# A change to a kernel

A Trainium2 kernel in Tile. Each change is traced through the code before it is run; then its result is given, and at the end why.

## The inputs

From the reference program:

~~~python
D_MODEL = 1024
BATCH = 1
SEQ = 256
DEPTH = 2
HEAD_DIM = 64
GDN_WIDTH = 3 * D_MODEL // 8
CONV_WIDTH = D_MODEL // 4
FOX_WIDTH = D_MODEL - GDN_WIDTH - CONV_WIDTH
MIX_WIDTH = GDN_WIDTH + CONV_WIDTH + FOX_WIDTH
GDN_HEADS = GDN_WIDTH // HEAD_DIM
FOX_HEADS = FOX_WIDTH // HEAD_DIM
GDN_SHORT_CONV = 4
GDN_CHUNK = 64
CONV_KERNEL = 31
FOX_BLOCK = 128
FFN_DENSE = ((8 * D_MODEL // 3 + 127) // 128) * 128
N_EXPERTS = 8
TOP_K = 2
FFN_EXPERT = 7 * D_MODEL // 2
MOE_BLOCK = 128
N_DENSE = (DEPTH + 1) // 2
N_MOE = DEPTH // 2
DEEPNORM_ALPHA = (2 * DEPTH) ** 0.25
DEEPNORM_BETA = (8 * DEPTH) ** -0.25
LN_EPS = 1e-5
NORM_EPS = 1e-6
IN_SIZES = (GDN_WIDTH, GDN_WIDTH, GDN_WIDTH, GDN_HEADS, GDN_HEADS, GDN_WIDTH,
            2 * CONV_WIDTH,
            FOX_WIDTH, FOX_WIDTH, FOX_WIDTH, FOX_HEADS)
IN_COLS = sum(IN_SIZES)
DEPTH_2 = 1
CHUNK = 64
Q_BLOCK = 128
A_HEADS = 8
A_HEAD_DIM = 64
A_WIDTH = A_HEADS * A_HEAD_DIM
IDX_HEADS = 4
IDX_DIM = 64
TOPK_MAX = 256
def setup_inputs(seed=0):
    out = dict(first_inputs(seed))
    for name, value in second_inputs(seed + 1).items():
        if name != "x":
            out[name + "_2"] = value
    return out
def setup_inputs(seed=0):
    import zlib
    import numpy as np
    out = dict(_drawn_inputs(seed))
    spreads = {}
    factors = {'gdn_norm_w': 3.026,
     'cnv_dw_b': 3.656,
     'cnv_ln_g': 3.473,
     'cnv_ln_b': 7.7,
     'ffn1_norm_2': 4.639,
     'mix_norm_2': 3.427,
     'a_q_gain_2': 8.0,
     'a_k_gain_2': 8.0,
     'ssm_lambda_re_2': 64.0,
     'ssm_lambda_im_2': 27.8,
     'ssm_log_dt_2': 30.232,
     'ssm_b_re_2': 39.816,
     'ssm_b_im_2': 40.448,
     'ssm_c_re_2': 40.36,
     'ssm_c_im_2': 39.4,
     'mem_norm_2': 8.0,
     'm_q_gain_2': 8.0,
     'm_k_gain_2': 8.0,
     'ffn2_norm_2': 7.118,
     'final_norm_2': 7.762,
     'rel_bias_2': 4.414}
    for name, (base, spread) in spreads.items():
        noise = np.random.default_rng([zlib.crc32(name.encode()), seed]).standard_normal(out[name].shape)
        drawn = base * np.exp(spread * noise) if base else spread * noise
        out[name] = jnp.asarray(drawn.astype(out[name].dtype))
    for name, factor in factors.items():
        out[name] = (out[name] * factor).astype(out[name].dtype)
    return out
~~~

## The kernel

This version passes the check below. Parts that the changes do not touch are left out, as marked.

~~~python
import math
from contextlib import ExitStack, contextmanager
import numpy as np
import concourse.bass as bass
import concourse.tile as tile
from concourse import mybir
F32 = mybir.dt.float32
F32R = mybir.dt.float32r
BF16 = mybir.dt.bfloat16
I32 = mybir.dt.int32
U32 = mybir.dt.uint32
AF = mybir.ActivationFunctionType
# ... lines 13 to 15 left out
P = 128
D = 1024
KC = D // P
# ... lines 19 to 23 left out
NE = 8
CONSTS = [("ident", 128), ("tri", 128), ("tri64", 128), ("one64", 128), ("mcaus", 128), ("iota", 128), ("strict", 128),
          ("anti", 128), ("one16", 128), ("id64", 64), ("mcaus64", 64), ("mstrict64", 64), ("low32", 32), ("id16", 16),
          ("in16", 4), ("even16", 2), ("even32", 2)]
def make_consts():
    i = np.arange(P)
    r, c = i[:, None], i[None, :]
    same = (r // 64) == (c // 64)
    out = {}
    out["ident"] = (r == c)
# ... lines 34 to 80 left out
class Net:
    def __init__(self, ctx, tc, A, dbg=None):
# ... lines 83 to 87 left out
        self.raw = E(tc.tile_pool(name="raw", bufs=4))
# ... lines 89 to 98 left out
        self.ident = self.C["ident"]
# ... lines 100 to 106 left out
        nc.vector.tensor_copy(self.identb, self.ident)
# ... lines 108 to 111 left out
        nc.vector.tensor_copy(self.pair.rearrange("k p (o d) -> k (p o) d", o=2), self.ident[:18, 0:6, None].to_broadcast([18, 6, 64]))
        self.unit = {}
        for n, v in (("m8", -8.0),):
            self.unit[n] = self.cp.tile([18, 18], F32R, name=f"unit_{n}")
            nc.vector.tensor_scalar(self.unit[n], self.ident[:18, :18], v, None, op0=ALU.mult)
# ... lines 117 to 131 left out
    def weights(self, src, n=2048):
        nc = self.nc
        raw = self.extra.pop(0) if self.extra else self.raw.tile([P, 2048], F32, name="raw")
        nc.sync.dma_start(raw[:, :n], src)
        parts = []
        for o in range(0, n, 1024):
            m = min(1024, n - o)
            wh = self.wp.tile([P, 1024], F32R, name="wh")
            nc.scalar.activation(wh[:, :m], raw[:, o:o + m], AF.Copy)
# ... lines 141 to 151 left out
        with self.tc.tile_pool(name="ps", bufs=1, space=bass.MemoryType.PSUM) as pool:
            self.pp, self.tags = pool, tags
            yield
    def ps(self, tag, name):
        return self.pp.tile([P, 512], F32, name=f"{tag}_{name}", tag=tag, bufs=self.tags[tag])
# ... lines 157 to 168 left out
    def proj_a(self, src, xT, tiles=2):
        xh, xl = xT
        parts = self.weights(src, 1024 * tiles)
        ps = self.ps("a", "pA").rearrange("p (t n) -> p t n", t=2)
# ... lines 173 to 178 left out
    def proj_b(self, src, xT, cols=256, nk=8):
        xh, xl = xT
        ps = self.ps("a", "pB").rearrange("p (t n) -> p t n", t=2)
# ... lines 182 to 193 left out
    def proj_s(self, tag, src, xT, cols, sb):
# ... lines 195 to 197 left out
        ps = self.ps("a", "pS")
        for k in range(8):
            self.mm3(ps[:cols, :T], wh[:, k, :], wl[:, k, :], xh[:, k, :], xl[:, k, :], k == 0, k == 7)
        self.nc.scalar.activation(sb, ps[:cols, :T], AF.Copy)
        ps = self.ps(tag, "pSt").rearrange("p (t n) -> p t n", t=2)
        for t in range(2):
            self.nc.tensor.transpose(ps[:, t, :cols], sb[:, t * P:t * P + P], self.ident[:cols, :cols])
        return ps[:, :, :cols]
    def split_t(self, tag, x, hl, kcs, gains=None, src0=0):
# ... lines 207 to 210 left out
        for b in range(0, len(kcs), step):
            sub = kcs[b:b + step]
            ps = self.ps(tag, "tr").rearrange("p (k t n) -> p k t n", k=2, t=2)
            for i, kc in enumerate(sub):
                for t in range(2):
                    o = (src0 + kc - kcs[0]) * P
                    nc.tensor.transpose(ps[:, i, t, :], x[:, t, o:o + P], self.ident)
            if gains is None:
                k0, n = sub[0], len(sub)
                src = ps[:, :n].rearrange("p k t n -> p k (t n)")
                nc.scalar.activation(hi[:, k0:k0 + n, :], src, AF.Copy)
                nc.vector.tensor_tensor(lo[:, k0:k0 + n, :], src, hi[:, k0:k0 + n, :].bitcast(F32), op=ALU.subtract)
            else:
                for i, kc in enumerate(sub):
                    src = ps[:, i].rearrange("p t n -> p (t n)")
                    g = gains[:, kc:kc + 1]
                    nc.scalar.activation(hi[:, kc, :], src, AF.Copy, scale=g)
                    nc.vector.scalar_tensor_tensor(lo[:, kc, :], src, g, hi[:, kc, :].bitcast(F32),
                                                   op0=ALU.mult, op1=ALU.subtract)
    def new_xT(self):
        return (self.ap.tile([P, 8, T], F32R, name="xTh"), self.ap.tile([P, 8, T], F32R, name="xTl"))
    def load_rows(self, t, name, r0, n):
        src = self.A[name]
        self.nc.gpsimd.dma_start(t[:, :n, :], bass.AP(tensor=src.tensor, offset=src.offset + r0 * D,
                                                     ap=[[0, P], [D, n], [1, D]]))
# ... lines 236 to 241 left out
        S = self.nc.scalar
        S.activation(t, src, AF.Exp, scale=-1.0)
        S.activation(t, t, AF.Ln, bias=self.bias(1.0))
        return S.activation(t, t, AF.Exp, scale=-1.0)
    def table(self, name, after=None):
# ... lines 247 to 251 left out
    def ffn(self, fp, s1, s3, s2, xT, evac, spare=iter(())):
# ... lines 253 to 255 left out
        def up(j):
# ... lines 257 to 263 left out
            nc.scalar.activation(hh, s, AF.Copy)
# ... lines 265 to 288 left out
    def mixer1(self, l, x, xT):
        nc, A, ident = self.nc, self.A, self.ident
        V, S, PE = nc.vector, nc.scalar, nc.tensor
# ... lines 292 to 294 left out
        def mm(out, lhsT, rhs, start=True, stop=True, **kw):
            PE.matmul(out, lhsT, rhs, start=bool(start), stop=bool(stop), skip_group_check=True, **kw)
# ... lines 297 to 301 left out
        ps = self.proj_s("g", wS[l], xT, 18, mp.tile([18, T], F32, name="projs", tag="rowf"))
# ... lines 303 to 306 left out
        S.activation(ay, ay, AF.Exp, scale=-1.0)
# ... lines 308 to 320 left out
        ps = self.ps("g", "cum").rearrange("p (t n) -> p t n", t=2)
# ... lines 322 to 332 left out
        rows = mp.tile([18, 2, T], F32R, name="rowsT")
        ps = self.ps("g", "rows")
        for t in range(2):
            PE.transpose(ps[:18, t * P:t * P + P], cum[:, t, 0:18], ident)
        S.activation(rowf, ps[:18, :T], AF.Copy)
        S.activation(rows[:, 0, :], ps[:18, :T], AF.Copy)
        V.tensor_tensor(rows[:, 1, :], rowf, rows[:, 0, :].bitcast(F32), op=ALU.subtract)
# ... lines 340 to 348 left out
        def conv4(out, ps, ct):
            w = cw[:, ct * 4:ct * 4 + 4]
            S.activation(out, ps, AF.Copy, scale=w[:, 3:4])
# ... lines 352 to 364 left out
        def decays(p):
            ps = self.ps("g", "eg")
            for i in range(2):
                mm(ps[:, :T], self.pair[:, p, :], rows[:, i, :], start=not i, stop=i)
            S.activation(EG[:, p, :], ps[:, :T], AF.Exp)
            for h in (2 * p, 2 * p + 1):
                pd = self.ps("g", "dec")[:, :T].rearrange("p (a t n) -> p a t n", a=2, t=2)
                for c in range(2):
                    for a in range(2):
                        row = 6 * a + h
                        mm(pd[half[c], a], ident[:18, row:row + 1].to_broadcast([18, 64]), rowv[:, :, half[c]],
# ... lines 376 to 380 left out
        def pair_front(p):
# ... lines 382 to 410 left out
            for i in range(2):
# ... lines 412 to 416 left out
                S.activation(lb[:, 4 * p + 2 * i:4 * p + 2 * i + 2].rearrange("p i r c -> p (i r c)"), pl, AF.Copy)
# ... lines 418 to 429 left out
        def invert32(p):
# ... lines 431 to 452 left out
            for q in (0, 64):
# ... lines 454 to 456 left out
                S.activation(x5[hi], px[hi], AF.Copy)
            yield
            pu = self.ps("g", "u64")[:, :P].rearrange("p (i n) -> p i n", i=4)
            for q in (0, 64):
# ... lines 461 to 463 left out
                S.activation(tu[lo, :, 32:64], pu[lo], AF.Copy)
            yield
        def token_k(p):
            kbg[p], kd[p] = (mp.tile([P, 2, P], F32, name=f"{n}{p}") for n in ("kbg", "kd"))
            ps = self.ps("g", "ktok")
            for t in range(2):
                PE.transpose(ps[:, t * P:t * P + P], kqs[p][:, 0, t * P:t * P + P], ident)
# ... lines 471 to 475 left out
        def value(ps, c):
# ... lines 477 to 482 left out
            for t in range(2):
                PE.transpose(ps[:, t * P:t * P + P], v[:, t * P:t * P + P], ident)
# ... lines 485 to 493 left out
        def solve(p):
# ... lines 495 to 505 left out
            S.activation(ut[:, :, p * P:p * P + P], pu[:, :T].rearrange("p (t n) -> p t n", t=2), AF.Copy)
            for c in range(2):
                S.activation(wT[:, p, :].rearrange("p (t n) -> p t n", t=2)[:, :, half[c]],
                             pw[c][:, :P].rearrange("p (t n) -> p t n", t=2), AF.Copy)
# ... lines 510 to 515 left out
        def spare(c):
            names = TILES_A[2 * c:2 * c + 2]
            ps = self.proj_a(wA[l, c][:, :1024 * len(names)], xT, tiles=len(names))
            for i, n in enumerate(names):
                if n[0] == "v":
                    value(ps[:, i, :], int(n[1]))
                else:
                    S.activation({"b": glu[:, 0:2], "a": glu[:, 2:4], "f": foxqk[:, 0:3], "g": foxqk[:, 3:6]}[n[0]][:, int(n[1]), :],
                                 ps[:, i, :], AF.Copy)
# ... lines 525 to 535 left out
        def fox():
# ... lines 537 to 540 left out
            S.activation(fv[:, :, 0:256], ps, AF.Copy)
            yield
            ps = self.proj_b(wB[l, 1], xT)
            S.activation(fv[:, :, 256:384], ps[:, :, 0:128], AF.Copy)
            S.activation(gate[:, :, 0:128], ps[:, :, 128:256], AF.Copy)
            yield
            for t in range(2):
# ... lines 548 to 550 left out
                pr = mp.tile([P, 6, T], F32, name="fp")
                for hs in ((0, 2), (1, 3), (4,), (5,)):
                    pl = self.ps("f", "fl").rearrange("p (i n) -> p i n", i=2)
                    for i, h in enumerate(hs):
                        for a in range(2):
                            mm(pl[:, i, :], self.unit["m8"][:, 12 + h:13 + h].to_broadcast([18, P]), rows[:, a, :],
# ... lines 557 to 570 left out
                for h0 in (0, 2, 4):
                    pt = self.ps("f", "fpt").rearrange("p (h s n) -> p h s n", h=2, s=2)
                    for i in range(2):
                        for tt in range(t + 1):
                            PE.transpose(pt[:, i, tt, :], pr[:, h0 + i, tt * P:tt * P + P], ident)
                    pT[h0] = mp.tile([P, 2, 2, P], F32, name="fpT", bufs=3)
                    S.activation(pT[h0][:, :, :t + 1, :], pt[:, :, :t + 1, :], AF.Copy)
# ... lines 578 to 595 left out
        def scan():
# ... lines 597 to 601 left out
            for j in range(4):
# ... lines 603 to 631 left out
                S.activation(o_sb[r, t, :], po[r, :384], AF.Copy)
# ... lines 633 to 671 left out
        def gates():
            gsg = late[3]
            ps = self.proj_b(wB[l, 2], xT)
            S.activation(gate[:, :, 128:384], ps, AF.Copy)
# ... lines 676 to 683 left out
        for c in range(2):
            g = msc[:, 3 + c:4 + c]
            S.activation(mT[0][:, 3 + c, :], cv[:, c, :], AF.Copy, scale=g)
# ... lines 687 to 711 left out
    def layer_norm_T(self, tag, r, st, rows, n=4, silu=False):
# ... lines 713 to 719 left out
        xT = self.new_xT()
        for h in range(2):
            s = slice(h * 512, h * 512 + 512)
            for t in range(2):
                nc.vector.scalar_tensor_tensor(r[:, t, s], r[:, t, s], mv[:, t, 0:1], rows[:, 0, s], op0=ALU.subtract, op1=ALU.mult)
                nc.vector.scalar_tensor_tensor(r[:, t, s], r[:, t, s], rs[:, t:t + 1], rows[:, 1, s], op0=ALU.mult, op1=ALU.add)
            self.split_t(tag, r, xT, range(4 * h, 4 * h + 4), src0=4 * h)
        return xT
    def layer_norm_x(self, r, st, rows):
        nc = self.nc
        mv, rs = self.ap.tile([P, 2, 2], F32, name="bnmv"), self.ap.tile([P, 2], F32, name="bnrs")
        self.table(LOGEXP, nc.scalar.activation(rs, st[:, :, 0, 0], AF.Copy))
# ... lines 732 to 734 left out
        for t in range(2):
            nc.vector.scalar_tensor_tensor(r[:, t, :], r[:, t, :], mv[:, t, 0:1], rows[:, 0, :], op0=ALU.subtract, op1=ALU.mult)
            nc.vector.scalar_tensor_tensor(r[:, t, :], r[:, t, :], rs[:, t:t + 1], rows[:, 1, :], op0=ALU.mult, op1=ALU.add)
        return r
    def to_T(self, tag, x):
        xT = self.new_xT()
# ... lines 741 to 744 left out
        r, st = x, self.new_stats()
        def evac(t, h, ps):
            s = slice(h * 512, h * 512 + 512)
            nc.vector.scalar_tensor_tensor(r[:, t, s], x[:, t, s], ALPHA, ps, op0=ALU.mult, op1=ALU.add)
            nc.vector.bn_stats(out=st[:, t, h, :], in_=r[:, t, s])
        self.ffn(fp, lambda j: A["ffn_w1"][j], lambda j: A["ffn_w3"][j], lambda j: A["ffn_w2"][j], xT, evac, spare)
        return r, st
    def moe(self, fp, x, xT):
        nc, A, ident = self.nc, self.A, self.ident
        V, S, PE = nc.vector, nc.scalar, nc.tensor
        ps = self.proj_s("t", A["router"], xT, NE, fp.tile([NE, T], F32, name="projs"))
        lg = fp.tile([P, 2, NE], F32, name="lg")
        V.tensor_copy(lg, ps)
        sel, gt = fp.tile([P, 2, NE], F32, name="sel"), fp.tile([P, 2, NE], F32, name="gt")
        iota = self.C["iota"]
        m8, f8, o2 = fp.tile([P, 2, 8], F32, name="m8"), fp.tile([P, 2, 2], F32, name="f8"), fp.tile([P, 2, 2, NE], F32, name="oh8")
        i8 = fp.tile([P, 2, 8], U32, name="i8")
        for t in range(2):
            V.max(out=m8[:, t, :], in_=lg[:, t, :])
            V.max_index(out=i8[:, t, :], in_max=m8[:, t, :], in_values=lg[:, t, :])
        V.tensor_copy(f8, i8[:, :, 0:2])
        V.tensor_tensor(o2, iota[:, None, None, :NE].to_broadcast([P, 2, 2, NE]), f8[:, :, :, None].to_broadcast([P, 2, 2, NE]), op=ALU.is_equal)
        V.tensor_tensor(sel, o2[:, :, 0], o2[:, :, 1], op=ALU.add)
        ps = self.ps("t", "pos").rearrange("p (t n) -> p t n", t=2)
        for t in range(2):
            if t:
                PE.matmul(ps[:, t, :NE], self.ones, sel[:, 0, :], start=True, stop=False, skip_group_check=True)
            PE.matmul(ps[:, t, :NE], self.C["strict"], sel[:, t, :], start=not t, stop=True, skip_group_check=True)
        pos = fp.tile([P, 2, NE], F32, name="pos")
        V.scalar_tensor_tensor(pos, ps[:, :, :NE], 1.0, sel, op0=ALU.add, op1=ALU.mult)
        V.tensor_scalar(pos, pos, -1.0, None, op0=ALU.add)
        xh, xl = fp.tile([P, 2, D], F32R, name="xtokh"), fp.tile([P, 2, D], F32R, name="xtokl")
        for t in range(2):
            S.activation(xh[:, t, :], x[:, t, :], AF.Copy)
            V.tensor_tensor(xl[:, t, :], x[:, t, :], xh[:, t, :].bitcast(F32), op=ALU.subtract)
        oh = fp.tile([P, 2, NE, P], F32R, name="oh")
        for e in range(NE):
            for t in range(2):
                V.tensor_scalar(oh[:, t, e, :], iota, pos[:, t, e:e + 1], None, op0=ALU.is_equal)
        def gather(e):
            g = (fp.tile([P, 8, 2 * P], F32R, name="xeh", bufs=2), fp.tile([P, 8, 2 * P], F32R, name="xel", bufs=2))
            for k in range(8):
                pg = self.ps("t", "gat").rearrange("p (a n) -> p a n", a=2)
                for a, src in enumerate((xh, xl)):
                    for t in range(2):
                        PE.matmul(pg[:, a, :], src[:, t, k * P:k * P + P], oh[:, t, e:e + 2, :],
                                  start=t == 0, stop=t == 1, skip_group_check=True)
                S.activation(g[0][:, k, :], pg[:, 0, :], AF.Copy)
                self.last = V.tensor_copy(g[1][:, k, :], pg[:, 1, :])
            return g
        def up(e, b, xe):
            o = slice((e % 2) * P, (e % 2) * P + P)
            pp = []
            for nm in ("moe_w1", "moe_w3"):
                ps = self.ps("a", "up")
                k0 = 0
                for c in range(2):
                    for wh, wl in self.weights(A[nm][e, b, c]):
                        for k in range(2):
                            s = slice(k * 512, k * 512 + 512)
                            self.mm3(ps, xe[0][:, k0, o], xe[1][:, k0, o], wh[:, s], wl[:, s], k0 == 0, k0 == 7)
                            k0 += 1
                pp.append(ps)
            s = fp.tile([P, 512], F32, name="mos", bufs=2)
            self.last = S.activation(s, pp[0], AF.Silu)
            V.tensor_tensor(s, s, pp[1], op=ALU.mult)
            return s
        def down(e, b, s, py):
            pt = self.ps("t", "hT")
            for i in range(4):
                PE.transpose(pt[:, i * P:i * P + P], s[:, i * P:i * P + P], ident)
            hh, hl = fp.tile([P, 4, P], F32R, name="moh", bufs=2), fp.tile([P, 4, P], F32R, name="mol", bufs=2)
            ptv = pt.rearrange("p (k n) -> p k n", k=4)
            S.activation(hh, ptv, AF.Copy)
            V.tensor_tensor(hl, ptv, hh.bitcast(F32), op=ALU.subtract)
            k = 0
            for c in range(2):
                for wh, wl in self.weights(A["moe_w2"][e, 2 * b + c]):
                    for h in range(2):
                        hs = slice(h * 512, h * 512 + 512)
# ... lines 825 to 831 stand in the diff
                V.tensor_tensor(yl[:, hs], py[h], yh[:, hs].bitcast(F32), op=ALU.subtract)
            for t in range(2):
                for h in range(2):
                    hs = slice(h * 512, h * 512 + 512)
                    pc = self.ps("t", "comb")
# ... lines 837 to 843 stand in the diff
        for e in range(0, NE, 2):
            pt = self.ps("t", "ohT").rearrange("p (e t n) -> p e t n", e=2, t=2)
            for i in range(2):
                for t in range(2):
                    PE.transpose(pt[:, i, t, :], ohf[:, t, e + i, :], ident)
            S.activation(ohT[:, e:e + 2], pt, AF.Copy)
        g = fp.tile([P, 4, 2], F32, name="g")
        V.tensor_tensor(g[:, 0], m8[:, :, 1], m8[:, :, 0], op=ALU.subtract)
        self.table(SILU, S.activation(g[:, 1], g[:, 0], AF.Exp))
        V.tensor_scalar(g[:, 2], g[:, 1], 1.0, None, op0=ALU.add)
        V.reciprocal(g[:, 2], g[:, 2])
        V.tensor_tensor(g[:, 3], g[:, 1], g[:, 2], op=ALU.mult)
        for t in range(2):
            V.tensor_scalar(gt[:, t, :], o2[:, t, 0], g[:, 2, t:t + 1], None, op0=ALU.mult)
            V.scalar_tensor_tensor(gt[:, t, :], o2[:, t, 1], g[:, 3, t:t + 1], gt[:, t, :], op0=ALU.mult, op1=ALU.add)
        acc = x
        with self.tc.issue_after(self.last.ins):
            V.tensor_scalar(acc, x, ALPHA, None, op0=ALU.mult)
        for e in range(NE):
            py = None
            for b in range(7):
                if (e, b) == (0, 1):
                    self.extra = early
                s = up(e, b, xe)
                if prev is not None:
                    down(*prev)
                    if prev[1] == 6:
                        combine(prev[0], prev[3])
                if b == 0:
                    py = [self.ps("y", "y0"), self.ps("y", "y1")]
                prev = (e, b, s, py)
            if e % 2 and e + 1 < NE:
                xe = gather(e + 1)
        down(*prev)
        combine(prev[0], prev[3])
        pc = self.ps("t", "cnt")
        for t in range(2):
            PE.matmul(pc[:, :NE], self.ones, sel[:, t, :], start=t == 0, stop=t == 1)
        mxf, mxi = fp.tile([P, 1], F32, name="mxf"), fp.tile([P, 1], I32, name="mxi")
        V.tensor_reduce(mxf, pc[:, :NE], axis=AX.X, op=ALU.max)
        V.tensor_copy(mxi, mxf)
        most = nc.values_load(mxi[0:1, 0:1], min_val=0, max_val=T)
        with self.tc.If(most > P):
            ecur = fp.tile([P, 1], F32, name="ecur")
            V.memset(ecur, 0.0)
            with self.tc.For_i(0, NE, 1) as e:
                one = fp.tile([P, 2, NE], F32, name="one")
                V.tensor_scalar(one[:, 0, :], iota[:, :NE], ecur, None, op0=ALU.is_equal)
                V.tensor_scalar(ecur, ecur, 1.0, None, op0=ALU.add)
                pe, ge = fp.tile([P, 2], F32, name="pe"), fp.tile([P, 2], F32, name="ge")
                for dst, src in ((pe, pos), (ge, gt)):
                    for t in range(2):
                        V.tensor_tensor(one[:, 1, :], one[:, 0, :], src[:, t, :], op=ALU.mult)
                        V.tensor_reduce(dst[:, t:t + 1], one[:, 1, :], axis=AX.X, op=ALU.add)
                V.tensor_scalar(pe, pe, -float(P), None, op0=ALU.add)
                o2, oT2 = fp.tile([P, 2, P], F32, name="o2", tag="xel", bufs=2), fp.tile([P, 2, P], F32, name="oT2", tag="xel", bufs=2)
                pt, pg = self.ps("t", "o2"), self.ps("t", "g2")
                for t in range(2):
                    V.tensor_scalar(o2[:, t, :], iota, pe[:, t:t + 1], None, op0=ALU.is_equal)
                    PE.transpose(pt[:, t * P:t * P + P], o2[:, t, :], ident)
                    PE.matmul(pg[:, 0:1], o2[:, t, :], ge[:, t:t + 1], start=t == 0, stop=t == 1)
                V.tensor_copy(oT2, pt[:, :T].rearrange("p (t n) -> p t n", t=2))
                g2 = fp.tile([P, 1], F32, name="g2")
                V.tensor_copy(g2, pg[:, 0:1])
                x2 = fp.tile([P, 8, P], F32, name="x2", tag="xeh", bufs=2)
                for k in range(8):
                    pg = self.ps("t", "g2")
                    for i in range(4):
# ... lines 912 to 918 stand in the diff
                        ps = self.ps("a", "up2")
                        for c in range(2):
                            w = self.raw.tile([P, 2048], F32, name="raw")
                            nc.sync.dma_start(w, A[nm][bass.ds(e, 1), b, c].rearrange("o p n -> (o p) n"))
                            for k in range(4):
                                PE.matmul(ps, x2[:, 4 * c + k, :], w[:, k * 512:k * 512 + 512], start=c + k == 0, stop=c + k == 4)
                        pp.append(ps)
                    s2 = fp.tile([P, 512], F32, name="mos", bufs=2)
                    S.activation(s2, pp[0], AF.Silu)
                    V.tensor_tensor(s2, s2, pp[1], op=ALU.mult)
                    pt = self.ps("t", "hT2")
                    for i in range(4):
                        PE.transpose(pt[:, i * P:i * P + P], s2[:, i * P:i * P + P], ident)
                    h2 = fp.tile([P, 4, P], F32, name="h2", tag="moh", bufs=2)
                    V.tensor_copy(h2, pt.rearrange("p (k n) -> p k n", k=4))
                    for c in range(2):
                        w = self.raw.tile([P, 2048], F32, name="raw")
                        nc.sync.dma_start(w, A["moe_w2"][bass.ds(e, 1), 2 * b + c].rearrange("o p n -> (o p) n"))
                        for h in range(2):
                            py = self.ps("a", "y2")
                            hs = slice(h * 512, h * 512 + 512)
                            for k in range(2):
                                PE.matmul(py, h2[:, 2 * c + k, :], w[:, k * 1024 + h * 512:k * 1024 + h * 512 + 512], start=k == 0, stop=k == 1)
                            if b + c == 0:
                                V.tensor_scalar(y2[:, hs], py, g2, None, op0=ALU.mult)
                            else:
                                V.scalar_tensor_tensor(y2[:, hs], py, g2, y2[:, hs], op0=ALU.mult, op1=ALU.add)
                for t in range(2):
                    for h in range(2):
                        hs = slice(h * 512, h * 512 + 512)
                        py = self.ps("a", "y2")
                        PE.matmul(py, oT2[:, t, :], y2[:, hs], start=True, stop=True)
                        V.tensor_tensor(acc[:, t, hs], acc[:, t, hs], py, op=ALU.add)
        return acc
    def rms_T(self, tag, tp, x, gains, silu=False):
        nc = self.nc
        ss = tp.tile([P, 2], F32, name="rmss", bufs=2)
        xn = tp.tile([P, 2, D], F32, name="rmsx")
        for t in range(2):
            nc.scalar.activation(xn[:, t, :], x[:, t, :], AF.Square, accum_out=ss[:, t:t + 1])
        last = self.rsqrt(ss, ss, 1.0 / D, 1e-6)
        if silu:
            self.table(SILU, last)
        for t in range(2):
            nc.vector.tensor_scalar(xn[:, t, :], x[:, t, :], ss[:, t:t + 1], None, op0=ALU.mult)
        xT = self.new_xT()
        self.split_t(tag, xn, xT, range(8), gains=gains)
        return xT
    def ffn2(self, fp, i, x, final=None):
        A, nc = self.A, self.nc
        xT = self.rms_T("a", fp, x, self.col2(f"f{i}n"), silu=True)
        r = x
        def evac(t, h, ps):
            s = slice(h * 512, h * 512 + 512)
            nc.vector.scalar_tensor_tensor(r[:, t, s], ps, 0.5, x[:, t, s], op0=ALU.mult, op1=ALU.add)
        w, o = A[f"ffn{i}_in"], A[f"ffn{i}_out"]
        self.ffn(fp, lambda j: w[j], lambda j: w[11 + j], lambda j: o[j], xT, evac)
        return r
    def norm_heads(self, tp, ps, n, gain, out, tag="g"):
        nc = self.nc
        w = n * T
        pv = ps.rearrange("p c t -> p (c t)")
        sq = tp.tile([P, 512], F32, name="nhsq", bufs=2)
        last = nc.scalar.activation(sq[:, :w], pv, AF.Square)
        if tag == "a":
            self.table(LOGEXP, last)
        p2 = self.ps(tag, "nh")
        nc.tensor.matmul(p2[:, :w], self.C["one64"], sq[:, :w], start=True, stop=True)
        self.rsqrt(sq[:, :w], p2[:, :w], 1.0 / 64, 1e-6)
        nc.vector.scalar_tensor_tensor(out, pv, gain, sq[:, :w], op0=ALU.mult, op1=ALU.mult)
    def discretize(self):
        nc, A = self.nc, self.A
        V, S = nc.vector, nc.scalar
        self.p2 = self.cp.tile([P, N2], F32, name="p2")
        nc.gpsimd.dma_start(self.p2, A["pcol2"])
        c2 = self.col2
        self.mag = self.cp.tile([P, 8], F32, name="mag")
        def sm(name):
            return self.cp.tile([P, 8], F32, name=name)
        lr, li = c2("lre"), c2("lim")
# ... lines 999 to 1033 left out
    def prepare2(self, tp):
        nc, A, ident = self.nc, self.A, self.ident
        V, S, PE = nc.vector, nc.scalar, nc.tensor
# ... lines 1037 to 1042 left out
        mem, xn = tp.tile([P, 2, D], F32, name="mem"), tp.tile([P, D], F32, name="memsq")
        nc.gpsimd.dma_start(mem, A["mem"])
        ss = tp.tile([P, 2], F32, name="memss")
# ... lines 1046 to 1048 left out
        self.rsqrt(ss, ss, 1.0 / D, 1e-6)
# ... lines 1050 to 1052 left out
        mT = tuple(tp.tile([P, 8, T], F32R, name=f"memT{i}") for i in range(2))
# ... lines 1054 to 1056 left out
        ps = self.proj_a(A["mem_k"], mT)
        self.norm_heads(tp, ps, 2, c2("mkg"), self.mkT.rearrange("p c t -> p (c t)"), "a")
        yield
        ps = self.proj_b(A["mem_v"], mT)
        S.activation(self.mv, ps, AF.Copy)
        yield
        rb, bk = tp.tile([32, 8], F32, name="rb"), tp.tile([32, 512], F32, name="bk")
        nc.gpsimd.dma_start(rb, A["rel_bias"])
        nc.gpsimd.dma_start(bk, A["buckets"])
        ps = self.ps("a", "bv")
        PE.matmul(ps[:8, :], rb, bk, start=True, stop=True)
        bv = tp.tile([8, 512], F32, name="bv")
# ... lines 1069 to 1077 left out
        bb = tp.tile([P, 2, 8, 2, 16], F32, name="bb")
        V.memset(bb, 0.0)
        V.memset(self.cT, 0.0)
        t3, t4 = tp.tile([P, 8, 16], F32, name="t3s"), tp.tile([P, 8, 16], F32, name="t4s")
# ... lines 1082 to 1087 left out
        for i in range(2):
            for hf in range(2):
                ps = self.ps("a", "bbT")
                PE.transpose(ps[:, :P], bb[:, i, 4 * hf:4 * hf + 4].rearrange("p s g c -> p (s g c)"), ident)
# ... lines 1092 to 1098 left out
        tb = tp.tile([P, 2, 8, T], F32, name="tb")
# ... lines 1100 to 1104 left out
        e1, e2 = tp.tile([P, 8, P], F32, name="e1"), tp.tile([P, 8, P], F32, name="e2")
# ... lines 1106 to 1124 left out
    def mixer2(self, x):
        nc, A, ident = self.nc, self.A, self.ident
        V, S, PE = nc.vector, nc.scalar, nc.tensor
        mp, c2 = self.mp, self.col2
        xT = self.rms_T("g", mp, x, c2("mxn"))
        wA = A["w2_in_a"]
        half = (slice(0, 64), slice(64, 128))
        def mm(out, lhsT, rhs, start=True, stop=True, **kw):
            PE.matmul(out, lhsT, rhs, start=bool(start), stop=bool(stop), skip_group_check=True, **kw)
# ... lines 1134 to 1139 left out
        ps = self.proj_a(wA[2], xT)
        S.activation(us, ps, AF.Copy)
        ps = self.proj_a(wA[0], xT)
        S.activation(ki, ps[:, 0, :], AF.Copy)
        self.norm_heads(mp, ps[:, 1:2, :], 1, c2("akg"), ka)
        ps = self.proj_a(wA[1], xT)
        S.activation(qi, ps, AF.Copy)
        ps = self.proj_s("g", A["w2_in_s"], xT, 68, mp.tile([68, T], F32, name="projs"))
# ... lines 1148 to 1225 left out
        def split(tags, src, n):
            hl = tuple(mp.tile([P, n, T], F32R, name=f"{t}s", tag=t) for t in tags)
            S.activation(hl[0], src, AF.Copy)
            V.tensor_tensor(hl[1], src, hl[0].bitcast(F32), op=ALU.subtract)
            return hl
        def softmax(out, lgt, nh, scale):
# ... lines 1232 to 1238 left out
            for h in range(nh):
                last = S.activation(out[:, h, :], out[:, h, :], AF.Copy, scale=sx[:, 2, h:h + 1])
            return last
        om = mp.tile([P, 2, T], F32, name="om")
        def memory(t):
# ... lines 1244 to 1254 left out
            for o in range(2):
                pt = self.ps("g", "mpt")
                for i in range(2):
                    for m in range(2):
                        PE.transpose(pt[:, (2 * i + m) * P:(2 * i + m) * P + P], lgt[:, 2 * i + o, m * P:m * P + P], ident)
                pT = mp.tile([P, 4, P], F32, name="mpT", bufs=2)
                S.activation(pT, pt.rearrange("p (i n) -> p i n", i=4), AF.Copy)
# ... lines 1262 to 1268 left out
        def attend(t):
# ... lines 1270 to 1287 left out
            for m in range(t + 1):
                for h in range(0, 8, 4):
                    pt = self.ps("g", "apt").rearrange("p (h n) -> p h n", h=4)
                    for i in range(4):
                        PE.transpose(pt[:, i, :], bt[:, h + i, m * P:m * P + P], ident)
                    S.activation(pT[:, m, h:h + 4, :], pt, AF.Copy)
# ... lines 1294 to 1299 left out
            self.last2 = S.activation(oT[0][:, :, ts], pv, AF.Copy)
            V.tensor_tensor(oT[1][:, :, ts], pv, oT[0][:, :, ts].bitcast(F32), op=ALU.subtract)
            yield
        G = [mp.tile([P, 2, D], F32, name=f"gate{b}") for b in range(3)]
        def gates():
            for b in (2, 1, 0):
                for c in range(4):
                    ps = self.proj_b(A["w2_in_g"][4 * b + c], xT)
                    S.activation(G[b][:, :, c * 256:c * 256 + 256], ps, AF.Copy)
# ... lines 1309 to 1378 left out
    def finish(self, tp, x, out):
        nc = self.nc
        rows = tp.tile([P, 2, D], F32, name="rows")
        self.load_rows(rows, "fin", 0, 1)
        ss = tp.tile([P, 2], F32, name="rmss", bufs=2)
        y = tp.tile([P, 2, D], F32, name="rmsx")
        for t in range(2):
            nc.scalar.activation(y[:, t, :], x[:, t, :], AF.Square, accum_out=ss[:, t:t + 1])
            self.rsqrt(ss[:, t:t + 1], ss[:, t:t + 1], 1.0 / D, 1e-6)
            nc.vector.scalar_tensor_tensor(y[:, t, :], x[:, t, :], ss[:, t:t + 1], rows[:, 0, :], op0=ALU.mult, op1=ALU.mult)
# ... lines 1389 to 1413 left out
def pack_first(I):
    out = {"consts": make_consts()}
    w = I["w_in"]
    a = np.concatenate([w[:, :, W_IN_A], zeros(2, D, 128)], 2)
    out["w_in_a"] = pack_a(a)
    out["w_in_b"] = pack_b(w[:, :, W_IN_B])
    out["w_in_s"] = pack_b(w[:, :, W_IN_S], 18)[:, 0]
    out["w_out"] = pack_b(I["w_out"])
    cols = {}
    for l in range(2):
        cw = I["gdn_conv_w"][l]
        cw = np.concatenate([cw[:, 384:768], cw[:, 0:384], cw[:, 768:]], 1)
        rowp = np.concatenate([I["gdn_dt_bias"][l], zeros(6), I["fox_f_bias"][l], I["gdn_a_log"][l]])
        cols[f"rowp{l}"] = np.broadcast_to(rowp, (P, 24))
        cols[f"cw{l}"] = cw.reshape(4, 9, P).transpose(2, 1, 0).reshape(P, 36)
        cols[f"mix{l}"] = chan(I["mix_scale"][l], 8)
        cols[f"gnw{l}"] = np.concatenate([I["gdn_norm_w"][l]] * 2)[:, None]
        cols[f"dww{l}"] = I["cnv_dw_w"][l].reshape(31, 2, P).transpose(2, 1, 0).reshape(P, 62)
        cols[f"dwb{l}"] = chan(I["cnv_dw_b"][l], 2)
        cols[f"clg{l}"] = chan(I["cnv_ln_g"][l], 2)
        cols[f"clb{l}"] = chan(I["cnv_ln_b"][l], 2)
    out["pcol1"] = np.ascontiguousarray(np.concatenate([cols[n] for n, _ in PCOLS1], 1))
    out["ln_mix"] = np.concatenate([np.stack([I["ln_mix_g"][l], I["ln_mix_b"][l]]) for l in range(2)])
    out["ln_ffn"] = np.concatenate([np.stack([I["ln_ffn_g"][l], I["ln_ffn_b"][l]]) for l in range(2)])
    out["ffn_w1"] = pack_a(I["ffn_w1"][0])
    out["ffn_w3"] = pack_a(I["ffn_w3"][0])
    out["ffn_w2"] = pack_rows(I["ffn_w2"][0])
    out["router"] = pack_b(I["moe_router"][0], NE)[0]
    for n in ("moe_w1", "moe_w3"):
        w = I[n][0].reshape(NE, 2, 4, P, 7, 512).transpose(0, 4, 1, 3, 2, 5)
        out[n] = np.ascontiguousarray(w).reshape(NE, 7, 2, P, 2048)
    out["moe_w2"] = pack_rows(I["moe_w2"][0])
    return out
W2_A = [896 + i % 64 for i in range(128)] + [512 + i % 64 for i in range(128)] + list(range(640, 896))
W2_A += list(range(964, 1220)) + list(range(0, 512)) + list(range(1220, 1476))
W2_S = list(range(576, 640)) + list(range(960, 964))
def pack_second(I):
    out = {"limit": make_limit(), "buckets": make_buckets(), "rel_bias": I["rel_bias_2"]}
    w = I["w_in_2"][0]
    out["w2_in_a"] = pack_a(w[:, W2_A])
    out["w2_in_s"] = pack_b(w[:, W2_S], 68)[0]
    out["w2_in_g"] = pack_b(w[:, 1476:])
    out["mem"] = np.ascontiguousarray(I["mem_2"][0].reshape(2, P, D).transpose(1, 0, 2))
    out["mem_k"] = pack_a(I["w_mem_kv_2"][0][:, :256])[0]
    out["mem_v"] = pack_b(I["w_mem_kv_2"][0][:, 256:])[0]
    out["w_o_m"] = pack_rows(I["w_o_m_2"][0])
    out["w_o_a"] = pack_b(I["w_o_a_2"][0], 512)
    out["w_glu"] = np.concatenate([pack_rows(I["w_glu_2"][0][:, :D]), pack_rows(I["w_glu_2"][0][:, D:])])
    out["w2_out"] = pack_b(I["w_out_2"][0])
    for i in (1, 2):
        out[f"ffn{i}_in"] = pack_a(I[f"ffn{i}_w_in_2"][0])
        out[f"ffn{i}_out"] = pack_rows(I[f"ffn{i}_w_out_2"][0])
    out["fin"] = I["final_norm_2"]
    cols = {"f1n": chan(I["ffn1_norm_2"][0], 8), "f2n": chan(I["ffn2_norm_2"][0], 8),
            "mxn": chan(I["mix_norm_2"][0], 8), "men": chan(I["mem_norm_2"][0], 8), "sd": chan(I["ssm_d_2"][0], 2)}
    for n, m in (("aqg", "a_q_gain_2"), ("akg", "a_k_gain_2"), ("mqg", "m_q_gain_2"), ("mkg", "m_k_gain_2")):
        cols[n] = np.concatenate([I[m][0]] * 2)[:, None]
    cols["lre"], cols["lim"] = (chan(I[n][0].reshape(-1), 8) for n in ("ssm_lambda_re_2", "ssm_lambda_im_2"))
    cols["ldt"] = chan(np.repeat(I["ssm_log_dt_2"][0], 64), 8)
    for n, m in (("bre", "ssm_b_re_2"), ("bim", "ssm_b_im_2")):
        cols[n] = I[m][0].reshape(8, P, 16).transpose(1, 0, 2).reshape(P, 128)
    for n, m in (("cre", "ssm_c_re_2"), ("cim", "ssm_c_im_2")):
        cols[n] = I[m][0].transpose(0, 2, 1).reshape(8, P, 16).transpose(1, 0, 2).reshape(P, 128)
    out["pcol2"] = np.ascontiguousarray(np.concatenate([cols[n] for n, _ in PCOLS2], 1))
    return out
def build(tc, A, out):
    with ExitStack() as ctx:
        net = Net(ctx, tc, A)
        nc = tc.nc
        def pool(name):
            return tc.tile_pool(name=name, bufs=1)
        x = net.ap.tile([P, 2, D], F32, name="x")
        nc.sync.dma_start(x, A["x"])
        net.discretize()
        with net.banks(a=2, g=4, f=2), pool("mix0") as net.mp:
            r, st = net.mixer1(0, x, net.to_T("g", x))
        with net.banks(a=4, acc=4), pool("ffn0") as fp:
            rows = net.load_rows(fp.tile([P, 2, D], F32, name="rows"), "ln_mix", 0, 2)
            xT = net.layer_norm_T("a", r, st, rows, silu=True)
            r, st = net.residual_ffn1(fp, 0, r, xT, net.prepare2(fp))
        with net.banks(a=2, g=4, f=2), pool("mix1") as net.mp:
            rows = net.load_rows(net.mp.tile([P, 2, D], F32, name="rows", tag="lb"), "ln_ffn", 0, 2)
            xT = net.layer_norm_T("g", r, st, rows, 2)
            r, st = net.mixer1(1, r, xT)
# ... lines 1498 to 1505 stand in the diff
                    nc.vector.bn_stats(out=st[:, t, h, :], in_=r[:, t, h * 512:h * 512 + 512])
            x = net.layer_norm_x(r, st, rows)
        with net.banks(a=4, acc=4), pool("ffn1") as fp:
            x = net.ffn2(fp, 1, x)
        with net.banks(a=2, g=4, f=2), pool("mix2") as net.mp:
            x = net.mixer2(x)
        with net.banks(a=4, acc=4), pool("ffn2") as fp:
            x = net.ffn2(fp, 2, x)
            net.finish(fp, x, out)
def kernel(**inputs):
    import concourse.bacc as _bacc
    from concourse.bass_utils import run_bass_kernel_spmd as _run
    I = {k: np.asarray(v) for k, v in inputs.items()}
    arrays = {**pack_first(I), **pack_second(I)}
    arrays["x"] = np.ascontiguousarray(I["x"][0].reshape(2, P, D).transpose(1, 0, 2))
    nc = _bacc.Bacc("TRN2", target_bir_lowering=False, num_devices=1)
    feeds, A = {}, {}
    for name, a in arrays.items():
        a = np.ascontiguousarray(a)
        feeds[f"in_{name}_dram"] = a
        A[name] = nc.dram_tensor(f"in_{name}_dram", a.shape, mybir.dt.from_np(a.dtype), kind="ExternalInput").ap()
    out = nc.dram_tensor("out_0_dram", (1, T, D), F32, kind="ExternalOutput").ap()
    with tile.TileContext(nc, schedule_with_timeline_sim=True) as tc:
        build(tc, A, out)
    r = _run(nc, [feeds], core_ids=[0])
    return r.results[0]["out_0_dram"]
~~~

## The check

Each version is built for the chip and then run in the instruction-level simulator with its race detector on. The run must end, and the outputs must be finite and agree with the reference within bounds. A version can fail by a data race, a semaphore race, a deadlock, NaN or inf, wrong values, a read of memory that it has not written, or a refusal by the build. The simulator fills memory that was never written with NaN and refuses most reads of bytes that still belong to an earlier tile. Tile gives a tile its slot at its first write; tiles of one tag take their slots in the order in which the code first writes them, while other ready work may be reordered; a deadlock over slots is found when the kernel is built.

## Change 1, to the kernel above

~~~diff
--- before.py
+++ after.py
@@ -825,7 +825,7 @@
                         self.mm3(py[h], hh[:, k, :], hl[:, k, :], wh[:, hs], wl[:, hs], b == 0 and k == 0, b == 6 and k == 3)
                     k += 1
         def combine(e, py):
-            yh, yl = fp.tile([P, D], F32R, name="yh"), fp.tile([P, D], F32R, name="yl")
+            yh, yl = fp.tile([P, 2, D], F32R, name="y").rearrange("p a n -> a p n")
             for h in range(2):
                 hs = slice(h * 512, h * 512 + 512)
                 S.activation(yh[:, hs], py[h], AF.Copy)
@@ -837,7 +837,8 @@
                     PE.matmul(pc, ohT[:, e, t, :], yh[:, hs], start=True, stop=False)
                     PE.matmul(pc, ohT[:, e, t, :], yl[:, hs], start=False, stop=True)
                     V.scalar_tensor_tensor(acc[:, t, hs], pc, gt[:, t, e:e + 1], acc[:, t, hs], op0=ALU.mult, op1=ALU.add)
-        early = [fp.tile([P, 2048], F32, name=f"early_{t}", tag=t, bufs=n) for t, n in (("early", 1), ("xeh", 2), ("xel", 2))]
+        early = [tp.tile([P, 2048], F32, name=f"early_{t}", tag=t, bufs=n)
+                 for tp, t, n in ((fp, "early", 1), (fp, "xeh", 2), (fp, "xel", 2), (fp, "y", 1), (fp, "ohT", 1), (fp, "rows", 1), (self.ap, "xTh", 1), (self.ap, "xTl", 1))]
         prev, xe = None, gather(0)
         ohf = oh.bitcast(F32)
         ohT = fp.tile([P, NE, 2, P], F32R, name="ohT")
@@ -912,7 +913,7 @@
                         src = (xh, xl)[i // 2].bitcast(F32)
                         PE.matmul(pg[:, :P], src[:, i % 2, k * P:k * P + P], o2[:, i % 2, :], start=i == 0, stop=i == 3)
                     V.tensor_copy(x2[:, k, :], pg[:, :P])
-                y2 = fp.tile([P, D], F32, name="y2", tag="yh")
+                y2 = fp.tile([P, D], F32, name="y2", tag="y")
                 for b in range(7):
                     pp = []
                     for nm in ("moe_w1", "moe_w3"):
@@ -1498,8 +1499,8 @@
         with net.banks(a=4, y=2, t=2), pool("moe") as fp:
             rows = net.load_rows(fp.tile([P, 2, D], F32, name="rows"), "ln_mix", 2, 2)
             xT = net.layer_norm_T("t", r, st, rows)
+            r = net.moe(fp, r, xT)
             rows = net.load_rows(fp.tile([P, 2, D], F32, name="rows"), "ln_ffn", 2, 2)
-            r = net.moe(fp, r, xT)
             st = net.new_stats()
             for t in range(2):
                 for h in range(2):
~~~

### Trace

1. The hunks in order.
 - Hunk 1: `combine` replaces two [P, D] tiles, tags `yh` and `yl`, by one [P, 2, D] tile, tag `y`, rearranged and unpacked.
 - Hunk 2: `early` grows from three [P, 2048] tiles to eight. It adds tags `y`, `ohT`, `rows` in `fp`, and `xTh`, `xTl` in `self.ap`.
 - Hunk 3: `y2` in the overflow branch moves from tag `yh` to tag `y`.
 - Hunk 4: the `ln_ffn` load of `rows` moves behind `net.moe`.

2. Hunk 1, shape and space. [P, 2, D] in F32R is 8192 bytes per partition, and the two old tiles were 4096 each, so the total is unchanged. After `rearrange("p a n -> a p n")` the outer dimension has length 2, and each part should be a [P, D] view: `yh` is bytes 0..4095, `yl` is 4096..8191. Does unpacking such a view work, with the partition dimension leading again after the index? No printed line unpacks a rearranged tile this way, so a small doubt about the builder stays. Given the views, the writes `yh[:, hs]` and `yl[:, hs]` cover all that `comb` reads, and engines and memories are as before.

3. Hunk 2, who takes which tile. `self.extra = early` is set at `(e, b) == (0, 1)`, ahead of `up(0, 1)`. `weights` does `self.extra.pop(0)` and then `nc.sync.dma_start(raw[:, :n], src)`, which is each tile's first write.
 - `up(0, 1)` calls `weights` for two names by two `c`: pops 1 to 4 are `early`, `xeh`, `xel`, `y`.
 - `down(0, 0)` calls it for `c` = 0, 1: pops 5 and 6 are `ohT`, `rows`.
 - `up(0, 2)`: pops 7 and 8 are `xTh`, `xTl`.
 - From then on the list is empty and `self.raw` serves.

4. Tags `xeh`, `xel`, with 2 slots. `gather(0)` takes one slot of each, the early tile takes the other, and `gather(2)` comes after e=1. Its slot frees once the weight split has read the early tile or the experts using `gather(0)` are done; neither needs `gather(2)`. This closes.

5. Tag `y`, 1 slot. `early_y` is written at (0, 1). The first `y` of `combine` is written when `combine(0)` runs, after `down(0, 6)` during trip (1, 0). The early tile's readers are the splits of `up(0, 1)`, long before. `combine(0)`'s tile frees after its `comb` matmuls, so `combine(1)` can follow. The order closes.

6. Tag `ohT`, 1 slot. Is the original `ohT` dead when pop 5 is written? It is `fp.tile([P, NE, 2, P], F32R, name="ohT")`, with the default tag `ohT`, in the pool opened by `pool("moe")` with `bufs=1`. Size is 8·2·128·4 = 8192 bytes, equal to the early tile, and with `bufs=1` there is one slot. Its first write is `S.activation(ohT[:, e:e + 2], pt, AF.Copy)`, in the `for e in range(0, NE, 2)` loop printed ahead of the expert loop. It therefore holds the slot first.
 Its readers are `PE.matmul(pc, ohT[:, e, t, :], yh[:, hs], ...)` and the `yl` twin in `combine(e, py)`, for e = 0, ..., 7. The last is the `combine(prev[0], prev[3])` after the loop. Until then the slot is not released.

7. Following the wait around. The pop-5 DMA loads `moe_w2[0, 0]` for `down(0, 0)` and waits for the slot of `ohT`. That load feeds `wh, wl`, and these feed `self.mm3(py[h], ...)` with k = 0, 1, the start of the accumulation group in `py`. `combine(0)` reads `py[h]` in `S.activation(yh[:, hs], py[h], AF.Copy)`, then reads `ohT`. So the release of `ohT` needs `combine(0)`, which needs `py`, which needs the split of pop 5, which needs the release of `ohT`. The cycle is closed.

8. Can a reordering avoid it? Tiles of one tag are first written in code order, so `early_ohT` cannot precede `ohT`. The `early` list being made above the `ohT` call does not matter, because the slot goes by first write. No second slot exists: the early call itself asks for 1.

9. Tag `rows`. The `ln_mix` tile is last read in `layer_norm_T`, before `moe`; pop 6 follows. With hunk 4 the `ln_ffn` rows are first written after `moe`, behind pop 6, and are read by `layer_norm_x` after their load. Without that move this tag would have had a similar cycle; with it, it closes.

10. Tags `xTh`, `xTl`. `xT` was filled by `layer_norm_T`. The visible reader within `moe` is `proj_s`, finished early, because token gathers use `xtokh`, `xtokl`. 8·256·4 = 8192 bytes matches. The next `new_xT` comes after `moe`. The bufs of `self.ap` are on a left-out line, but no later reader holds these slots.

11. Hunk 3: `y2` needs 4096 bytes of the 8192-byte slot, after the last `combine`. It closes.

12. Weighing. The cycle on tag `ohT` is certain on every schedule and is met while the build assigns slots. The only competitor is the unpacking in hunk 1, an unconfirmed builder question that would show as a refusal. The forecast is a deadlock over the `ohT` slot, found at build.

Verdict before the run: it deadlocks (chance of passing: 3 in 100).

### Result

The version deadlocked.

~~~text
DeadlockException: Deadlock detected!
Tile rows_15802 (needed by I-15803, InstDMACopy from kernel.py::234) is waiting for a slot of tag 'rows' (without tag= or offset=, a tile's tag is its name) of pool 'moe' (bufs=1); all of that tag's slots are held by early_rows_6661.
Tile early_ohT_6660 (needed by I-6952, InstDMACopy from kernel.py::135) is waiting for a slot of tag 'ohT' of pool 'moe' (bufs=1); all of that tag's slots are held by ohT_6722.
Tile raw_7139 (needed by I-7140, InstDMACopy from kernel.py::135) is waiting for a slot of tag 'raw' (without tag= or offset=, a tile's tag is its name) of pool 'raw' (bufs=4); all of that tag's slots are held by raw_7038, raw_7060, raw_7094, raw_7116.
If the tiles on a line above must be live at the same time, raise bufs= for their tag or give some of them another tag.
  line 1529, in kernel: with tile.TileContext(nc, schedule_with_timeline_sim=True) as tc:
~~~

## Trying a fix

Step 7 found this fault: `early_ohT_6660`, needed by I-6952, waits for the only `ohT` slot, held by `ohT_6722` until the last `combine`. The stalled split leaves `early_rows_6661` and the four `raw` tiles held, so `rows_15802` and `raw_7139` wait behind it. Only the `ohT` entry must go.

~~~diff
--- before.py
+++ after.py
@@ -839,5 +839,5 @@
                     V.scalar_tensor_tensor(acc[:, t, hs], pc, gt[:, t, e:e + 1], acc[:, t, hs], op0=ALU.mult, op1=ALU.add)
         early = [tp.tile([P, 2048], F32, name=f"early_{t}", tag=t, bufs=n)
-                 for tp, t, n in ((fp, "early", 1), (fp, "xeh", 2), (fp, "xel", 2), (fp, "y", 1), (fp, "ohT", 1), (fp, "rows", 1), (self.ap, "xTh", 1), (self.ap, "xTl", 1))]
+                 for tp, t, n in ((fp, "early", 1), (fp, "xeh", 2), (fp, "xel", 2), (fp, "y", 1), (fp, "rows", 1), (self.ap, "xTh", 1), (self.ap, "xTl", 1))]
         prev, xe = None, gather(0)
         ohf = oh.bitcast(F32)
~~~

Seven early tiles remain. `down(0, 0)` takes `rows` and `xTh`, and `up(0, 2)` takes `xTl` and then `raw`. Their earlier users end before the expert loop, and the later users of `y` and `rows` come after the splits. The `ohT` tag keeps its 8192 bytes, so space does not grow. The remaining risk is the left-out setup of `self.ap`, or a fault in the rearranged `y` that shows only when the kernel runs. Chance of passing: 90 in 100.

The patched version passed the check.

The run confirms that dropping the `ohT` entry cures the deadlock; the patched version was not run on a chip. It adds no order and gives up one of the eight early tiles. "Only the `ohT` entry must go" is too narrow: `ohT` could instead be built after `down(0, 0)` and before the first `combine`. No run tested the `y`, `xTh` and `xTl` entries or the moved `rows` load alone.

## Why change 1 failed

The rule, from the check's text, is that a tile gets its slot at its first write, and tiles of one tag are first written in code order. With one slot, the earlier tile's last reader may therefore not depend on what the later tile loads. Before the change `early` used the tags `early`, `xeh` and `xel`, so `ohT` had its tag to itself.

On a chip. The build stops while the instructions are being ordered, so no program exists and nothing reaches a chip.

The trace in hindsight. The forecast of a deadlock was right. Steps 6 and 7 decided it, and both hold.

Step 2's doubt about unpacking is settled: the build traced `combine` and reached scheduling without a refusal, and the patched version computes right values with it. Step 9's view of `rows` also holds: with the cycle gone, the `ln_ffn` load behind `net.moe` gets its slot. Step 10 left the `bufs` of `self.ap` on an unprinted line; the patched version uses the same `xTh` and `xTl` entries and passes.

To carry over. When a staging buffer borrows the tag of a longer-lived tile with one slot, list both first writes in code order and check that the earlier tile's last reader does not depend on what the later one loads.
